# A change to a kernel

A Trainium2 kernel in raw Bass. Each change is traced through the code before it is run; then its result is given, and at the end why.

## The inputs

From the reference program:

~~~python
D_MODEL = 2048
BATCH = 1
SEQ = 256
DEPTH = 2
GRID_W = 64
D_MIX = D_MODEL
N_MIXERS = 4
D_GROUP = D_MIX // N_MIXERS
HEAD_DIM = 64
N_NA_HEADS = D_GROUP // HEAD_DIM
N_RET_HEADS = D_GROUP // HEAD_DIM
N_FFT_GROUPS = 4
FFT_GROUP_DIM = D_GROUP // N_FFT_GROUPS
NA_KH_MAX = 8
NA_KW = 16
RET_CHUNK = 128
CONV_WIDTH = 31
ROPE_BASE = 10000.0
EPS = 1e-6
N_IN_PIECES = 13
D_IN = N_IN_PIECES * D_GROUP
CTX_LEN = 256
N_MIXERS_2 = 2
N_POOL_LAYERS = (DEPTH + N_MIXERS_2 - 1) // N_MIXERS_2
N_MLA_LAYERS = DEPTH // N_MIXERS_2
POOL_WIDTH = D_MODEL
POOL_GROUPS = 4
POOL_GROUP_DIM = POOL_WIDTH // POOL_GROUPS
POOL_WINDOWS = (2, 4, 8, 16)
MLA_HEADS = 16
Q_LORA_RANK = 512
KV_LORA_RANK = 512
QK_NOPE_DIM = 128
QK_ROPE_DIM = 64
V_HEAD_DIM = 128
MLA_WIDTH = MLA_HEADS * V_HEAD_DIM
MLA_IN_WIDTH = Q_LORA_RANK + KV_LORA_RANK + QK_ROPE_DIM + MLA_WIDTH
MLA_SCALE = (QK_NOPE_DIM + QK_ROPE_DIM) ** -0.5
Q_BLOCK = 128
NORM_EPS = 1e-6
_drawn_inputs = setup_inputs
def setup_inputs(seed=0):
    out = dict(first_inputs(seed))
    for name, value in second_inputs(seed + 1).items():
        if name != "x":
            out[name + "_2"] = value
    return out
def setup_inputs(seed=0):
    import zlib
    import numpy as np
    out = dict(_drawn_inputs(seed))
    spreads = {}
    factors = {'norm_g': 8.0,
     'b_ada': 5.537,
     'na_rel_bias': 8.0,
     'conv_b': 8.0,
     'conv_ln_g': 8.0,
     'conv_ln_b': 8.0,
     'final_g': 29.602,
     'ada_b_2': 11.691,
     'pool_b_grp_2': 42.521,
     'mla_q_norm_2': 10.513,
     'post_norm_2': 3.232,
     'pool_scale_2': 4.172,
     'mla_kv_norm_2': 3.258}
    for name, (base, spread) in spreads.items():
        noise = np.random.default_rng([zlib.crc32(name.encode()), seed]).standard_normal(out[name].shape)
        drawn = base * np.exp(spread * noise) if base else spread * noise
        out[name] = __import__('jax').numpy.asarray(drawn.astype(out[name].dtype))
    for name, factor in factors.items():
        out[name] = (out[name] * factor).astype(out[name].dtype)
    return out
~~~

## The kernel

This version passes the check below. Parts that the changes do not touch are left out, as marked.

~~~python
from contextlib import ExitStack
import numpy as np
import concourse.bass as bass
from concourse import mybir
F32 = mybir.dt.float32
F32R = mybir.dt.float32r
ALU = mybir.AluOpType
ACT = mybir.ActivationFunctionType
AX_X = mybir.AxisListType.X
ds = bass.ds
P = 128
D = 2048
KT = D // P
SEQ = 256
TT = SEQ // P
DEPTH = 2
GRP = 512
NCH = GRP // P
# ... lines 19 to 28 left out
RING = 4
SLOT_K = 2
# ... lines 31 to 71 left out
ALL = SEQ + CTX
AT = ALL // P
# ... lines 74 to 76 left out
NOPE, ROPE, VD = 128, 64, 128
# ... lines 78 to 150 left out
def program(nc, x, w_in, w_small, w_out, ada_w, cols_d, rel_d, tab_d, ctx_in, pool_in, pool_grp, pool_out, mla_in,
# ... lines 152 to 154 left out
    with ExitStack() as ctx:
        def sb(name, shape, dt=F32, where=None):
            return (where or ctx).enter_context(nc.sbuf_tensor(name, shape, dt))
        def sem(name):
            return ctx.enter_context(nc.semaphore(name))
# ... lines 160 to 165 left out
        lgam = sb("lgam", [P, 32])
        mod = sb("mod", [P, 2, 48])
# ... lines 168 to 184 stand in the diff
        slab = sb("slab", [P, HEADS * 6 * GRID_W], where=phase_a)
        bm = sb("bm", [P, 6 * GRID_W], where=phase_a)
        sp_ = sb("sp_", [P, 2, TT * SEQ], where=phase_a)
        ptr = sb("ptr", [P, 2, TT * SEQ], where=phase_a)
        dec = sb("dec", [P, TT * SEQ], where=phase_a)
        gt = sb("gt", [P, NCH * SEQ], where=phase_a)
        yh = sb("yh", [P, NCH * SEQ], F32R, where=phase_a)
        yl = sb("yl", [P, NCH * SEQ], F32R, where=phase_a)
        sh = sb("sh", [P, NCH * SEQ], F32R, where=phase_a)
        sl = sb("sl", [P, NCH * SEQ], F32R, where=phase_a)
# ... lines 195 to 207 stand in the diff
        cqh = sb("cqh", [P, NCH, SEQ], F32R)
        cql = sb("cql", [P, NCH, SEQ], F32R)
        vb = sb("vb", [P, 2, AT * 2 * VD])
        krf = sb("krf", [P, ALL])
        rtab = sb("rtab", [P, 2 * SEQ + 2 * P])
# ... lines 213 to 217 left out
            return cols[:, a:a + n]
        def cu(name, i=0, n=1):
# ... lines 220 to 227 stand in the diff
        uv = nq[:, :].rearrange("p (r n) -> p r n", r=2)
        rp = nk[:, :].rearrange("p (r n) -> p r n", r=2)
        u = slab[:, 0:NCH * PADDED].rearrange("p (c t) -> p c t", c=NCH)
        yc = slab[:, NCH * PADDED:NCH * PADDED + NCH * SEQ].rearrange("p (c t) -> p c t", c=NCH)
        slab_v = slab[:, :].rearrange("p (h e c) -> p h e c", h=HEADS, e=6)
# ... lines 233 to 238 stand in the diff
        def bc(a, n):
            return a.unsqueeze(1).broadcast_to([P, n, a.shape[1]])
        x4 = xb[:, :].rearrange("p (t n) -> p t n", t=AT)
        ob = xb[:, :].rearrange("p (k t) -> p k t", k=KT)
        om = xb[:, 0:KT * SEQ].rearrange("p (k t) -> p k t", k=KT)
        free_ = xb[:, KT * SEQ:2 * KT * SEQ]
# ... lines 245 to 247 left out
        ckvr = vb[:, :, :].rearrange("p a n -> p (a n)").rearrange("p (c t) -> p c t", c=NCH)
# ... lines 249 to 253 left out
        rope_c, rope_s, rope_w = rtab[:, 0:SEQ], rtab[:, SEQ:2 * SEQ], rtab[:, 2 * SEQ:2 * SEQ + P]
        idm = rtab[:, 2 * SEQ + P:2 * SEQ + 2 * P]
# ... lines 256 to 261 stand in the diff
            hl_ = [a[:, r, 0:SLOT_K * UQ_W].rearrange("p (k n) -> p k n", k=SLOT_K) for a in (wh, wl)]
            for a, z in ((0, NOPE), (NOPE, NOPE + ROPE)):
                yield (raw[:, :, :, a:z],
                       *(t[:, :, 2 * a:2 * z].rearrange("p k (h n) -> p k h n", h=2) for t in hl_))
        ps = ctx.enter_context(nc.psum_tensor("ps", [P, 8, 512], F32))
        def bank(i, n=1):
            return ps[:, i:i + n, :].rearrange("p b n -> p (b n)")
        w_landed = [sem(f"w_landed{r}") for r in range(RING)]
        w_hi, w_lo, w_used = sem("w_hi"), sem("w_lo"), sem("w_used")
        ada_landed = [sem(f"ada_landed{r}") for r in range(ADA_RING)]
        early_bufs = (nq, nk, nv, rq, rk, rv, rsw, gt)
        early_landed = [sem(f"early_landed{r}") for r in range(len(early_bufs))]
        ada_used = sem("ada_used")
        ada_cols = sem("ada_cols")
        ada_read = sem("ada_read")
        consts_in, x_in, slab_in = sem("consts_in"), sem("x_in"), sem("slab_in")
        set_up = sem("set_up")
        csil_ok = sem("csil_ok")
        dch = sem("dch")
        ach = sem("ach")
        ssq_ok, var_ok, std_ok, rstd_ok, xn_ok = (sem(n) for n in ("ssq_ok", "var_ok", "std_ok", "rstd_ok", "xn_ok"))
        xT_ps, ht_ok, h_hi, h_lo = sem("xT_ps"), sem("ht_ok"), sem("h_hi"), sem("h_lo")
        piece_out = sem("piece_out")
        piece_fin = sem("piece_fin")
        na_scores, na_biased, na_exp, na_probs = (sem("na_" + n) for n in ("scores", "biased", "exp", "probs"))
        na_turned, na_pt, na_pv, na_out = (sem("na_" + n) for n in ("turned", "pt", "pv", "out"))
        rt_lag, rt_dec, rt_scores, rt_p = (sem("rt_" + n) for n in ("lag", "dec", "scores", "p"))
        rt_pv, rt_out, rt_sq, rt_ssq, rt_var, rt_std, rt_done = (
            sem("rt_" + n) for n in ("pv", "out", "sq", "ssq", "var", "std", "done"))
        ft_uv, ft_uv_sb, ft_y, ft_hi, ft_lo = (sem("ft_" + n) for n in ("uv", "uv_sb", "y", "hi", "lo"))
        cv_y, cv_mean, cv_d, cv_sq, cv_var, cv_v, cv_std, cv_n, cv_s, cv_lo = (
            sem("cv_" + n) for n in ("y", "mean", "d", "sq", "var_ps", "v", "std", "n", "s", "lo"))
        cv_hi, cv_tap = sem("cv_hi"), sem("cv_tap")
        small_ok, small_mul = sem("small_ok"), sem("small_mul")
        o_hi, o_lo = sem("o_hi"), sem("o_lo")
        x_back = sem("x_back")
# ... lines 298 to 311 stand in the diff
            sem("a_" + n) for n in ("s", "max", "exp", "p", "T", "pt", "pv", "o", "q", "k", "sw", "rope"))
        y_copied = sem("y_copied")
        p_sc2, a_m1, a_r, a_r1 = sem("p_sc2"), sem("a_m1"), sem("a_r"), sem("a_r1")
# ... lines 315 to 337 left out
        def _(sp):
# ... lines 339 to 345 left out
            with sp.Fori(0, DEPTH) as l:
                for g, (kind, at, s) in enumerate(layer_slots()):
# ... lines 348 to 355 left out
                    dst = w_raw[:, g % RING, :].rearrange("p (o k n) -> p o k n", k=SLOT_K, o=1)
# ... lines 357 to 362 left out
            def load(g, src, width=512, k=SLOT_K):
                sp.wait_ge(w_lo, g + 1)
                dst = w_raw[:, g % RING, 0:k * width].rearrange("p (k n) -> p k n", k=k)
# ... lines 366 to 376 left out
            for kind, i, n, _ in MLA_STAGES:
                for s in range(n):
                    k = slice(SLOT_K * s, SLOT_K * s + SLOT_K)
                    if kind == "kr":
                        sp.wait_ge(w_lo, g + 1)
                        dst = w_raw[:, g % RING, :].rearrange("p (k h n) -> p k h n", k=8, h=2)
# ... lines 383 to 390 left out
            with sp.Fori(0, PAIRS) as p:
                for i in range(4):
# ... lines 393 to 396 left out
                    dst = w_raw[:, r, 0:SLOT_K * w].rearrange("p (k n) -> p k n", k=SLOT_K)
# ... lines 398 to 404 left out
        def _(pool):
# ... lines 406 to 424 left out
            pool.wait_ge(stored, 16)
            for l in range(DEPTH):
# ... lines 427 to 435 left out
                def x_out(q):
                    pool.wait_ge(res_ok, l * 4 + q + 1)
                    a = slice(q * GRP, (q + 1) * GRP)
                    pool.dma_start(save_t[:, :, a], x2[:, :, a]).then_inc(stored, 16)
                for i in range(6 * ADA_SLOTS):
                    if i == ADA_FIRST[OUT_STEP + 1] + ADA_RING:
                        pool.wait_ge(o_lo, l * 8 + 8)
                        pool.wait_ge(stored, 16 + 64 * l)
                        pool.dma_start(x2, save_t).then_inc(x_back, 16)
# ... lines 445 to 447 left out
                    lay, piece = (l, 4 + j) if j < 2 else (l + 1, j - 2)
                    n = 4 * ADA_SLOTS + l * 6 * ADA_SLOTS + i
# ... lines 450 to 469 stand in the diff
                a = slice(q * GRP, (q + 1) * GRP)
# ... lines 471 to 486 stand in the diff
                pe.matmul(dst, ah, bh, start=start, stop=False, skip_group_check=True)
                pe.matmul(dst, al, bh, start=False, stop=False, skip_group_check=True)
                return pe.matmul(dst, ah, bl, start=False, stop=stop, skip_group_check=True)
            def slot(g, count, turned, bank0, k0, first, last, act_h, act_l):
                r = g % RING
                pe.wait_ge(w_lo, count + RING + 1)
                for kk in range(SLOT_K):
                    a, z = first and kk == 0, last and kk == SLOT_K - 1
                    k = k0 + kk
# ... lines 496 to 507 left out
            def ada_columns(n, bank_=7):
                pe.wait_ge(ada_used, (n + 1) * ADA_SLOTS + ADA_RING)
                if not (isinstance(n, int) and n == 0):
                    pe.wait_ge(ada_read, n)
# ... lines 512 to 521 left out
            with pe.Fori(0, DEPTH) as l:
                pe.wait_ge(xn_ok, l + 1)
                for n in range(8):
                    if n == 0:
                        pe.wait_ge(ada_read, l * 6 + 4)
# ... lines 527 to 534 stand in the diff
                    h = t - NA0 - 2
                    if 0 <= h < HEADS:
# ... lines 537 to 667 left out
                for q in range(4):
                    pe.wait_ge(dg_ok, l * 4 + q + 1)
                    if q:
                        pe.wait_ge(row_ok, l * 4 + q)
                    pe.wait_ge(ada_read, l * 6 + ada_made[0])
# ... lines 673 to 677 left out
                    else:
                        pe.wait_ge(res_ok, l * 4 + q - 1)
                    for i in range(BLK):
                        g = (OUT_STEP + 2 * q) * RING + i
                        s = OUT_ORDER[i]
                        if i == RING and OUT_STEP + 2 * q + 1 in ADA_END:
                            mixers(OUT_STEP + 2 * q + 1)
# ... lines 685 to 691 stand in the diff
                pe.matmul(ps[:, 7, :], ones[:, :], diag, start=True, stop=True).then_inc(row_ps, 1)
            def turn_x(n):
                pe.wait_ge(b_xn, n + 1)
                for k in range(KT):
# ... lines 696 to 703 stand in the diff
                pe.wait_ge(w_lo, g + RING + 1)
                for kk in range(SLOT_K):
                    a, z = first and kk == 0, last and kk == SLOT_K - 1
                    for j in range(chunks_):
                        w = slice(kk * 512 + j * P, kk * 512 + (j + 1) * P)
                        b, c = bank0 + j // per, (j % per) * n
                        mm = mm3(ps[:, b, c:c + n], wh[:, r, w], wl[:, r, w], ah[:, k0 + kk, 0:n], al[:, k0 + kk, 0:n],
# ... lines 711 to 724 left out
            for kind, i, n, _ in POOL_STAGES:
                if kind == "u" and i == 0:
                    pe.wait_ge(b_ht, KT - 4)
# ... lines 728 to 751 left out
                else:
                    pe.wait_ge(p_y, i - 1)
                    if i == 2:
                        ada_columns(20, 0)
                        pe.wait_ge(ada_read, 21)
                for s in range(n):
# ... lines 758 to 767 left out
                    else:
                        if i == 0:
                            pe.wait_ge(p_olo, s + 1)
                        slot_N(g, 4 * (i % 2), k0, s == 0, s == n - 1, bh, bl, AT)
# ... lines 772 to 774 left out
            for q in range(4):
                pe.wait_ge(t_dg, q + 1)
                pe.wait_ge(p_y, 4)
                if q:
                    pe.wait_ge(t_row, q)
# ... lines 780 to 786 stand in the diff
                    pe.wait_ge(b_ht, KT + KT - 4)
                elif kind == "cq":
                    pe.wait_ge(b_ht, KT + KT)
                elif kind == "kr":
                    ada_columns(22)
                    pe.wait_ge(ada_read, 23)
# ... lines 793 to 931 left out
            for q in range(4):
                pe.wait_ge(t_dg, 4 + q + 1)
                pe.wait_ge(a_o, MLA_HEADS)
                if q:
                    pe.wait_ge(t_row, 4 + q)
                pe.matmul(ps[:, 0, :], ones[:, :], dgm, start=True, stop=True).then_inc(t_ps, 1)
        @block.scalar
        def _(act):
            made = [0]
            def link(ins):
                made[0] += 1
                ins.then_inc(ach, 1)
                act.wait_ge(ach, made[0])
# ... lines 945 to 947 left out
            for i, n in enumerate(("c", "c2", "cctx")):
                link(act.activation(csil[:, i, :], cl(n, 0, 16), ACT.Silu))
            link(act.activation(small[:, 0:32], cl("logit", 0, 32), ACT.Abs))
            act.activation(small[:, 0:32], small[:, 0:32], ACT.Exp, scale=-1.0).then_inc(csil_ok, 1)
            def his(t, base, turn):
                for i in range(RING):
                    g = t * RING + i
                    act.wait_ge(w_landed[g % RING], turn * 16 + (t + 1) * 16)
                    act.wait_ge(w_used, base + g + 1)
                    act.activation(wh[:, g % RING, :], w_raw[:, g % RING, :], ACT.Copy).then_inc(w_hi, 1)
# ... lines 958 to 975 stand in the diff
                                   ACT.Copy).then_inc(h_hi, 1)
                def pieces_out(t):
                    p = t // 2 - 1
                    name = NAMES[p]
                    src = bank(2 * (p % 2), 2)
                    if name in ("na_q", "na_k", "na_v", "ret_v", "fft_x"):
                        dst = {"na_q": nq, "na_k": nk, "na_v": nv, "ret_v": rv, "fft_x": rsw}[name][:, :]
# ... lines 983 to 985 left out
                        act.activation(dst, src, ACT.Copy, scale=sc).then_inc(piece_out, 1)
                    elif name in ("ret_q", "ret_k"):
                        dst = rq if name == "ret_q" else rk
# ... lines 989 to 992 left out
                        for b in range(4):
                            c = b ^ 1
                            ins = act.activation(rsw[32 * b:32 * b + 32, :], src[32 * c:32 * c + 32, :], ACT.Copy,
                                                 scale=sc)
                        ins.then_inc(piece_out, 1)
                    elif name == "cv_a":
                        act.activation(u[:, :, HALO:HALO + SEQ], src.rearrange("p (c t) -> p c t", c=NCH),
                                       ACT.Copy).then_inc(piece_out, 1)
# ... lines 1001 to 1012 left out
                def mixers(t):
# ... lines 1014 to 1019 stand in the diff
                        act.wait_ge(na_turned, l * HEADS + h + 1)
                        if h >= 2:
                            act.wait_ge(na_pv, l * HEADS + h - 1)
                        act.activation(ptr[:, h % 2, :], ps[:, 5, :], ACT.Copy).then_inc(na_pt, 1)
                    h = t - NA0
                    if 0 <= h < HEADS:
                        act.wait_ge(na_biased, l * HEADS + h + 1)
                        for i in range(TT):
                            s = sp_[:, h % 2, i * SEQ:(i + 1) * SEQ]
                            ins = act.activation(s, s, ACT.Exp, bias=small[:, 46 + i:47 + i],
                                                 accum_out=small[:, 48 + i:49 + i])
# ... lines 1031 to 1036 left out
                    if 0 <= h < HEADS and h % 2:
                        act.wait_ge(rt_out, l * 4 + h // 2 + 1)
                        act.activation(sq_t, o[:, 8 + h // 2, :], ACT.Square).then_inc(rt_sq, 1)
# ... lines 1040 to 1049 left out
                    if t == LN0:
                        act.wait_ge(cv_d, l + 1)
                        act.activation(gt[:, :], yc.rearrange("p c t -> p (c t)"), ACT.Square).then_inc(cv_sq, 1)
                    if t == LN0 + 1:
                        rsqrt_std(cv_v, l + 1, ln_t, cv_std)
                        act.wait_ge(cv_n, l + 1)
                        for c in range(NCH):
                            g_, b_ = cu("ln_g", c), cu("ln_b", c)
                            act.activation(yc[:, c, :], yc[:, c, :], ACT.Silu, bias=b_, scale=g_).then_inc(cv_s, 1)
                        act.wait_ge(cv_s, l * NCH + 4)
                        act.activation(sh[:, :], yc.rearrange("p c t -> p (c t)"), ACT.Copy).then_inc(cv_hi, 1)
                for t in range(STEPS):
# ... lines 1062 to 1065 left out
                    if t in (SMALL_STEP, SMALL_STEP + 1):
                        for i in range(4):
# ... lines 1068 to 1073 left out
                            act.activation(hh[:, k:k + 2, :], o[:, k:k + 2, :], ACT.Copy).then_inc(o_hi, 1)
                    if t >= OUT_STEP and (t - OUT_STEP) % 2 == 0:
                        q = (t - OUT_STEP) // 2
                        act.wait_ge(row_ps, l * 4 + q + 1)
# ... lines 1078 to 1114 stand in the diff
                                   ACT.Copy).then_inc(b_hi, 1)
            def y_out(n, src, dst, t0, q, tiles_):
                act.activation(dst, src, ACT.Copy).then_inc(y_copied, 1)
                act.wait_ge(y_copied, n + 1)
                for t in range(tiles_):
                    ins = act.activation(src[:, t, :], src[:, t, :], ACT.Square,
# ... lines 1121 to 1128 stand in the diff
                    if i:
                        act.wait_ge(p_ps, 4 * i)
                    act.activation(ub[:, :, :], bank4(0, 4), ACT.Copy).then_inc(p_u, 1)
                elif kind == "grp":
# ... lines 1133 to 1138 stand in the diff
                        if s == 6:
                            act.wait_ge(p_grp, 16)
                        elif s == 0:
                            act.wait_ge(p_grp, 12)
                        act.activation(bh[:, 2 * s:2 * s + 2, :], ob[:, 2 * s:2 * s + 2, :], ACT.Copy).then_inc(p_ohi, 1)
                elif kind == "out":
                    q = i - 1
                    act.wait_ge(p_olo, 8)
                    y_out(q, bank4(4 * (q % 2), 4), x4[:, :, q * GRP:(q + 1) * GRP], 24, q, AT)
# ... lines 1148 to 1156 left out
            def tail(n, q, width, row_, off):
                act.wait_ge(t_ps, n + q + 1)
                if q:
                    act.wait_ge(t_mul, off + q * width)
                act.activation(row_, bank(4, 2) if width == 4 else ps[:, 0, :], ACT.Copy).then_inc(t_row, 1)
# ... lines 1162 to 1168 stand in the diff
                    act.activation(ckvr, bank4(0, 4), ACT.Copy).then_inc(m_out, 1)
                    act.wait_ge(m_out, 1)
                    act.activation(sqb, ckvr, ACT.Square).then_inc(m_sq, 1)
                elif kind == "kr":
                    act.wait_ge(w_used, KR0 + RING)
                    act.activation(cqr, bank(4, 2).rearrange("p (c t) -> p c t", c=NCH), ACT.Copy).then_inc(m_out, 1)
                    rsqrt_std(m_var, 1, rs_t, m_std)
                    act.wait_ge(m_out, 2)
                    act.activation(sqb[:, :, 0:SEQ], cqr, ACT.Square).then_inc(m_sq, 1)
                    act.wait_ge(m_n, 1)
                    act.activation(kvh[:, :, :], ckvr, ACT.Copy).then_inc(m_hi, 1)
                elif kind == "g" and i == 0:
                    act.activation(krr, ps[:, 6, :], ACT.Copy).then_inc(m_out, 1)
                    rsqrt_std(m_var, 2, rs_t[:, 0:SEQ], m_std)
                    act.wait_ge(m_n, 2)
# ... lines 1184 to 1189 stand in the diff
                for s in range(n):
                    hi(g, n16=1 + landed_twice(g))
# ... lines 1192 to 1196 left out
            def his_pair(p, which):
                for i in which:
# ... lines 1199 to 1202 left out
                    if i >= 2:
                        act.activation(wh[:, r, :], w_raw[:, r, :], ACT.Copy).then_inc(w_hi, 1)
# ... lines 1205 to 1208 left out
            def q_out(p, b):
                act.wait_ge(w_used, p * 4 + (PAIR0 + 2 + RING))
                act.activation(qm[:, b, :], bank(0, 2)[:, 0:768], ACT.Copy).then_inc(a_q, 1)
            def kv_out(p, b):
                act.wait_ge(w_used, p * 4 + (PAIR0 + 4 + RING))
                act.activation(km[:, b, :], bank(4, 2), ACT.Copy)
                act.activation(vb[:, b, :], bank(6, 2), ACT.Copy).then_inc(a_k, 1)
# ... lines 1216 to 1275 left out
        def _(dve):
            made = [0]
            def link(ins):
                made[0] += 1
                ins.then_inc(dch, 1)
                dve.wait_ge(dch, made[0])
            def ada_slot(buf, landed, land, k, vecs, c0):
                dve.wait_ge(landed, land)
                for v in range(vecs):
# ... lines 1285 to 1287 left out
                    else:
                        ins = dve.scalar_tensor_tensor(ada_acc[:, v, :], buf, c, ada_acc[:, v, :],
                                                       ALU.mult, ALU.add)
                ins.then_inc(ada_used, 1)
            def ada_result(n, kind, half, bias, norm, bank_=7):
# ... lines 1293 to 1295 left out
                ins = dve.tensor_tensor(m, src, bc(bias, 2), ALU.add)
# ... lines 1297 to 1327 left out
            def residual(l, q):
                dve.wait_ge(w_used, l * SLOTS_A + (OUT_STEP + 2 * q + 2) * RING + RING)
                dve.wait_ge(row_ok, l * 4 + q + 1)
                if q == 0:
                    dve.wait_ge(x_back, l * 16 + 16)
                y = bank(2 * (q % 2), 2).rearrange("p (t n) -> p t n", t=TT)
                g_ = gt[:, :].rearrange("p (t n) -> p t n", t=TT)
                if q:
                    dve.wait_ge(res_ok, l * 4 + q)
                dve.tensor_tensor(g_, y, bc(row, TT), ALU.mult).then_inc(gated, 1)
                dve.wait_ge(gated, l * 4 + q + 1)
                m = x2[:, :, q * GRP:(q + 1) * GRP]
                dve.tensor_tensor(m, m, g_, ALU.add).then_inc(res_ok, 1)
            def lo(t, i, base):
                g = t * RING + i
                dve.wait_ge(w_hi, base + g + 1)
# ... lines 1344 to 1350 stand in the diff
            def diag_row(n, src):
                for j in range(4):
                    ins = dve.tensor_scalar(diag[:, j * P:(j + 1) * P], ident, src[:, j:j + 1], None, ALU.mult)
                ins.then_inc(dg_ok, 1)
# ... lines 1355 to 1360 stand in the diff
                    else:
                        v_ = lgam[:, ds(l * per, n)] if name == "lgam" else csil_f[:, ds(l * per, n)]
# ... lines 1363 to 1365 left out
                for n in range(9):
                    if n < 8:
# ... lines 1368 to 1370 left out
                        for kk in range(2):
# ... lines 1372 to 1381 left out
                def rotate(a, n):
                    a = chunks(a)
                    w_ = chunks(rsw)
                    dve.tensor_tensor(a, a, bc(tb("rot_cos"), NCH), ALU.mult).then_inc(rot, 1)
# ... lines 1386 to 1412 left out
                def convolve(first, last):
                    for i in range(first, last):
# ... lines 1415 to 1422 left out
                        else:
                            dve.wait_ge(cv_tap, l * (TAPS * NCH) + i - NCH + 1)
                            ins = dve.scalar_tensor_tensor(yc[:, c, :], u[:, c, tap:tap + SEQ], w_, yc[:, c, :],
# ... lines 1426 to 1522 left out
                for t in range(STEPS):
# ... lines 1524 to 1535 left out
                    if CONV0 <= t < LN0:
                        n = -(-TAPS * NCH // CONV_STEPS)
                        convolve((t - CONV0) * n, min((t - CONV0 + 1) * n, TAPS * NCH))
                        if t == LN0 - 1:
                            dve.wait_ge(cv_tap, l * (TAPS * NCH) + TAPS * NCH)
                            dve.tensor_copy(small[:, 52:53], small[:, 44:45]).then_inc(cv_y, 1)
                    if t == OUT_STEP:
                        for m in range(2):
                            dst = o[:, 12 * m:12 * m + 4, :]
# ... lines 1545 to 1558 left out
                            diag_row(None, mod[:, 0, 32 + 4 * q:36 + 4 * q])
                    if t > OUT_STEP and (t - OUT_STEP) % 2 == 0:
# ... lines 1561 to 1586 stand in the diff
                    if k < KT:
                        if k >= 2:
                            dve.wait_ge(b_lo, n * KT + k - 1)
                        dve.wait_ge(b_T, n * KT + k + 1)
                        for v in range(2):
                            a = slice(v * SEQ, (v + 1) * SEQ)
                            ins = dve.tensor_scalar(buf(k)[:, a], ps[:, k % 8, a], mod[:, v, 16 + k:17 + k],
                                                    mod[:, v, k:k + 1], ALU.mult, ALU.add)
                        ins.then_inc(b_ht, 1)
                    if k:
                        dve.wait_ge(b_hi, n * KT + k)
                        dve.tensor_tensor(bl[:, k - 1, :], buf(k - 1), bh[:, k - 1, :].bitcast(F32),
                                          ALU.subtract).then_inc(b_lo, 1)
            def ada_more(n, vecs):
                if n % ADA_SLOTS:
# ... lines 1602 to 1608 stand in the diff
                    k = 4 * i + c
                    dve.tensor_scalar(ob[:, k, :], ob[:, k, :], cl("p_scale", k), None, ALU.mult).then_inc(p_sc2, 1)
                    dve.wait_ge(p_sc2, k + 1)
                    dve.scalar_tensor_tensor(ob[:, k, :], ps[:, 4 + c, :], cl("b_grp", k), ob[:, k, :], ALU.add,
# ... lines 1613 to 1654 left out
            def y_norm(n, tiles_, t0):
# ... lines 1656 to 1663 left out
                dve.wait_ge(t_gp, n + 1)
            def tail(n, q, v_count, dg, ident_, row_, y, add, width, off):
                if q:
                    dve.wait_ge(t_ps, 4 * n + q)
                for v in range(v_count):
                    for j in range(4):
                        ins = dve.tensor_scalar(dg[:, v * 512 + j * P:v * 512 + (j + 1) * P], ident_,
                                                mod[:, v, 32 + 4 * q + j:33 + 4 * q + j], None, ALU.mult)
                ins.then_inc(t_dg, 1)
                if q == 0:
                    dve.wait_ge(b_std, 2 if n == 0 else 4)
                    link(dve.reciprocal(st[:, 16:16 + width], st[:, 12:12 + width]))
                dve.wait_ge(t_row, 4 * n + q + 1)
                c = slice(q * GRP, (q + 1) * GRP)
                for t in range(width):
                    r_ = row_[:, (t // TT) * 512:(t // TT) * 512 + 512]
                    dve.scalar_tensor_tensor(y[:, t, c], y[:, t, c], st[:, 16 + t:17 + t], r_, ALU.mult,
                                             ALU.mult).then_inc(t_mul, 1)
                if n == 0:
                    dve.wait_ge(t_x, 32 * (q + 1))
                elif q == 0:
                    dve.wait_ge(x_back, 16 * DEPTH + 16)
                for t in range(width):
                    dve.wait_ge(t_mul, off + q * width + t + 1)
                    dst, x_ = add(t, c)
# ... lines 1689 to 1696 stand in the diff
                    ada_result(22, 2, 0, cl("b_ada", 3 * 48 + 32, 8), None)
                    dve.wait_ge(m_ssq, 1)
                    dve.tensor_scalar(rs_t, ps[:, 7, :], 1.0 / LORA, EPS, ALU.mult, ALU.add).then_inc(m_var, 1)
                    dve.wait_ge(m_std, 1)
                    link(dve.reciprocal(rs_t, rs_t))
                    for c in range(NCH):
                        ins = dve.scalar_tensor_tensor(ckvr[:, c, :], ckvr[:, c, :], cl("kv_norm", c), rs_t, ALU.mult,
# ... lines 1704 to 1707 left out
                elif kind == "g" and i == 0:
                    dve.wait_ge(m_ssq, 2)
                    dve.tensor_scalar(rs_t[:, 0:SEQ], ps[:, 7, 0:SEQ], 1.0 / LORA, EPS, ALU.mult,
                                      ALU.add).then_inc(m_var, 1)
                    dve.wait_ge(m_std, 2)
                    link(dve.reciprocal(rs_t[:, 0:SEQ], rs_t[:, 0:SEQ]))
                    for c in range(NCH):
                        ins = dve.scalar_tensor_tensor(cqr[:, c, :], cqr[:, c, :], cl("q_norm", c), rs_t[:, 0:SEQ],
# ... lines 1716 to 1728 left out
            def los_pair(p, which):
                for i in which:
# ... lines 1731 to 1736 left out
                    else:
                        for raw, hi_, lo_ in uq_parts(r):
                            ins = dve.tensor_tensor(lo_, raw, hi_.bitcast(F32), ALU.subtract)
# ... lines 1740 to 1848 left out
    args.append(nc.dram_tensor("x_save", (SEQ, D), F32, kind="Internal").ap())
# ... lines 1850 to 1853 left out
~~~

## The check

Each version is built for the chip and then run in the instruction-level simulator with its race detector on. The run must end, and the outputs must be finite and agree with the reference within bounds. A version can fail by a data race, a semaphore race, a deadlock, NaN or inf, wrong values, a read of memory that it has not written, or a refusal by the build. The simulator fills memory that was never written with NaN and refuses most reads of bytes that still belong to an earlier tile.

## Change 1, to the kernel above

~~~diff
--- before.py
+++ after.py
@@ -168,17 +168,15 @@
         csil = sb("csil", [P, 3, 16])
         ones = sb("ones", [P, P])
         small = sb("small", [P, 64])
+        xb = sb("xb", [P, AT * D])
+        xs = xb[:, 0:KT * SEQ]
+        nq, nk, nv, rq = (xb[:, KT * SEQ + i * NCH * SEQ:KT * SEQ + (i + 1) * NCH * SEQ] for i in range(4))
         phase_a = ExitStack()
         scr = sb("scr", [P, 3, 32], where=phase_a)
         cur = sb("cur", [P, CURW], where=phase_a)
         hh = sb("hh", [P, KT, SEQ], F32R, where=phase_a)
         hl = sb("hl", [P, KT, SEQ], F32R, where=phase_a)
         tab = sb("tab", [P, TABW], where=phase_a)
-        xs = sb("xs", [P, KT * SEQ], where=phase_a)
-        nq = sb("nq", [P, NCH * SEQ], where=phase_a)
-        nk = sb("nk", [P, NCH * SEQ], where=phase_a)
-        nv = sb("nv", [P, TT * GRP], where=phase_a)
-        rq = sb("rq", [P, NCH * SEQ], where=phase_a)
         rk = sb("rk", [P, NCH * SEQ], where=phase_a)
         rv = sb("rv", [P, TT * GRP], where=phase_a)
         rsw = sb("rsw", [P, NCH * SEQ], where=phase_a)
@@ -195,13 +193,11 @@
         phase_a.close()
         bh = sb("bh", [P, KT, ALL], F32R)
         bl = sb("bl", [P, KT, ALL], F32R)
-        xb = sb("xb", [P, AT * D])
         phase_p = ExitStack()
         ub = sb("ub", [P, AT, 512], where=phase_p)
         ph = sb("ph", [P, NCH, ALL], F32R, where=phase_p)
         pl = sb("pl", [P, NCH, ALL], F32R, where=phase_p)
         ptab = sb("ptab", [P, 4 * TT * SEQ], where=phase_p)
-        pid = sb("pid", [P, P], where=phase_p)
         phase_p.close()
         kvh = sb("kvh", [P, NCH, ALL], F32R)
         kvl = sb("kvl", [P, NCH, ALL], F32R)
@@ -220,8 +216,8 @@
             return cur[:, CUR[name][0] + i:CUR[name][0] + i + n]
         csil_f = csil[:, :, :].rearrange("p c k -> p (c k)")
         ident = tb("ident")
-        x2 = xs[:, :].rearrange("p (t n) -> p t n", t=TT)
-        o = xs[:, :].rearrange("p (k t) -> p k t", k=KT)
+        x2 = xs.rearrange("p (t n) -> p t n", t=TT)
+        o = xs.rearrange("p (k t) -> p k t", k=KT)
         chunks = lambda a: a[:, :].rearrange("p (c t) -> p c t", c=NCH)
         tiles = lambda a: a[:, :].rearrange("p (c t) -> p c t", c=TT)
         fx, nv_, rv_ = tiles(rsw), tiles(nv), tiles(rv)
@@ -233,6 +229,7 @@
         norm_t = sp_[:, 0, 0:SEQ]
         sq_t = sp_[:, 1, 0:SEQ]
         ln_t = sp_[:, 0, SEQ:2 * SEQ]
+        turn_d = sp_[:, 1, SEQ:2 * SEQ]
         ht = ptr
         diag = ptr[:, 0, :]
         row = dec[:, :]
@@ -256,6 +253,7 @@
         rq_t = ada_f[:, 2560:2816]
         dg2, rows2 = ptab[:, 0:1024], ptab[:, 1024:2048]
         dgm, rowm = ada_f[:, 1536:2048], ada_f[:, 2048:2560]
+        turn_b = lambda n: vb[:, 1, 0:512] if n else ub[:, 2, :]
         st = small
         def uq_parts(r):
             raw = w_raw[:, r, 0:SLOT_K * UQ_W].rearrange("p (k h n) -> p k h n", k=SLOT_K, h=2)
@@ -298,14 +296,15 @@
         dg_ok, row_ps, row_ok = sem("dg_ok"), sem("row_ps"), sem("row_ok")
         mod_ok, rot, halo, na_sum, gated, dch_l = (sem(n) for n in ("mod_ok", "rot", "halo", "na_sum", "gated", "dch_l"))
         cur_ok = sem("cur_ok")
-        res_ok, x_saved = sem("res_ok"), sem("x_saved")
-        fin_n, fin_x, stored = sem("fin_n"), sem("fin_x"), sem("stored")
+        res_ok, ssum_ok = sem("res_ok"), sem("ssum_ok")
+        fin_x, stored = sem("fin_x"), sem("stored")
         b_in, b_ssq, b_var, b_std, b_rstd, b_xn, b_T, b_ht, b_hi, b_lo = (
             sem("b_" + n) for n in ("in", "ssq", "var", "std", "rstd", "xn", "T", "ht", "hi", "lo"))
         p_u, p_ps, p_hi, p_lo, p_gate, p_grp, p_ohi, p_olo, p_y, p_sc = (
             sem("p_" + n) for n in ("u", "ps", "hi", "lo", "gate", "grp", "ohi", "olo", "y", "sc"))
-        t_gp, t_dg, t_ps, t_row, t_x, t_mul, t_add, t_save = (
-            sem("t_" + n) for n in ("gp", "dg", "ps", "row", "x", "mul", "add", "save"))
+        t_gp, t_dg, t_ps, t_row, t_x, t_mul, t_add = (
+            sem("t_" + n) for n in ("gp", "dg", "ps", "row", "x", "mul", "add"))
+        tabs_in = sem("tabs_in")
         m_out, m_sq, m_ssq, m_var, m_std, m_n, m_hi, m_lo, m_kr = (
             sem("m_" + n) for n in ("out", "sq", "ssq", "var", "std", "n", "hi", "lo", "kr"))
         a_s, a_max, a_exp, a_p, a_T, a_pt, a_pv, a_o, a_q, a_k, a_sw, a_rope = (
@@ -450,20 +449,19 @@
                     ada_load(n, lay, piece, i % ADA_SLOTS, n)
                 for q in range(len(X_OUT_AT), 4):
                     x_out(q)
+            save_v, ctx_v = (a.rearrange("(t p) n -> p t n", p=P) for a in (x_save, ctx_in))
+            pool.wait_ge(res_ok, 4 * DEPTH)
+            pool.dma_start(x4[:, TT:AT, :], ctx_v).then_inc(b_in, 16)
+            pool.dma_start(rtab[:, :], rope_tab_d).then_inc(tabs_in, 16)
+            pool.dma_start(ptab[:, :], pool_tab_d).then_inc(tabs_in, 16)
             pool.wait_ge(fin_x, 4)
             pool.wait_ge(stored, 16 + 64 * DEPTH)
-            save_v, ctx_v = (a.rearrange("(t p) n -> p t n", p=P) for a in (x_save, ctx_in))
             pool.dma_start(save_v, x2).then_inc(stored, 16)
-            pool.wait_ge(stored, 32 + 64 * DEPTH)
-            pool.wait_ge(row_ok, 4 * DEPTH + 4)
-            pool.dma_start(x4[:, 0:TT, :], save_v).then_inc(b_in, 16)
-            pool.dma_start(x4[:, TT:AT, :], ctx_v).then_inc(b_in, 16)
-            pool.dma_start(ptab[:, :], pool_tab_d).then_inc(b_in, 16)
-            pool.dma_start(pid[:, :], rope_tab_d[:, 2 * SEQ + P:2 * SEQ + 2 * P]).then_inc(b_in, 16)
             for i in range(6 * ADA_SLOTS):
                 j = i // ADA_SLOTS
                 ada_load(ADA_POOL0 + i, *((2, 4 + j) if j < 2 else (3, j - 2)), i % ADA_SLOTS, ADA_POOL0 + i)
             pool.wait_ge(p_sc, 1)
+            pool.wait_ge(stored, 32 + 64 * DEPTH)
             for q in range(4):
                 if q:
                     pool.wait_ge(t_add, 4 * q)
@@ -471,16 +469,16 @@
                 pool.dma_start(ub[:, 0:TT, :], save_v[:, :, a]).then_inc(t_x, 16)
                 pool.dma_start(ub[:, TT:AT, :], ctx_v[:, :, a]).then_inc(t_x, 16)
             pool.wait_ge(t_add, 16)
-            pool.dma_start(save_v, x4[:, 0:TT, :]).then_inc(t_save, 16)
-            pool.dma_start(rtab[:, :], rope_tab_d).then_inc(t_save, 16)
+            pool.dma_start(save_v, x4[:, 0:TT, :]).then_inc(stored, 16)
             for i in range(2 * ADA_SLOTS):
                 n = ADA_MLA0 + i
                 ada_load(n, 3, 4 + i // ADA_SLOTS, i % ADA_SLOTS, n)
             pool.wait_ge(p_olo, 16)
+            pool.wait_ge(stored, 48 + 64 * DEPTH)
             pool.dma_start(x4[:, 0:TT, :], save_v).then_inc(x_back, 16)
             pool.wait_ge(t_add, 16 + 8)
             pool.dma_start(out.rearrange("(t p) n -> p t n", p=P), x4[:, 0:TT, :]).then_inc(stored, 16)
-            pool.wait_ge(stored, 48 + 64 * DEPTH)
+            pool.wait_ge(stored, 64 + 64 * DEPTH)
         @block.tensor
         def _(pe):
             def mm3(dst, ah, al, bh, bl, start, stop):
@@ -527,8 +525,9 @@
                     for kk in range(2):
                         for t in range(TT):
                             k = 2 * n + kk
-                            mm = pe.transpose(ps[:, n, kk * SEQ + t * P:kk * SEQ + (t + 1) * P],
-                                              x2[:, t, k * P:(k + 1) * P], ident)
+                            mm = pe.matmul(ps[:, n, kk * SEQ + t * P:kk * SEQ + (t + 1) * P],
+                                           x2[:, t, k * P:(k + 1) * P], turn_d[:, t * P:(t + 1) * P],
+                                           start=True, stop=True)
                     mm.then_inc(xT_ps, 1)
                 ada_made = [4]
                 def mixers(t):
@@ -685,7 +684,6 @@
                         if q == 0:
                             pe.wait_ge(o_lo, l * 8 + i + 1)
                         slot(g, l * SLOTS_A + g, False, 2 * (q % 2), SLOT_K * s, i == 0, i == BLK - 1, hh, hl)
-            pe.wait_ge(fin_n, 1)
             for q in range(4):
                 pe.wait_ge(dg_ok, 4 * DEPTH + q + 1)
                 pe.wait_ge(row_ok, 4 * DEPTH + q)
@@ -696,8 +694,8 @@
                     if k >= 8:
                         pe.wait_ge(b_ht, n * KT + k - 7)
                     for t in range(AT):
-                        mm = pe.transpose(ps[:, k % 8, t * P:(t + 1) * P], x4[:, t, k * P:(k + 1) * P],
-                                          idm if n else pid[:, :])
+                        mm = pe.matmul(ps[:, k % 8, t * P:(t + 1) * P], x4[:, t, k * P:(k + 1) * P],
+                                       turn_b(n)[:, t * P:(t + 1) * P], start=True, stop=True)
                     mm.then_inc(b_T, 1)
             def slot_T(g, bank0, k0, first, last, ah, al, n, chunks_=NCH, per=1):
                 r = g % RING
@@ -780,7 +778,6 @@
                 for v in range(2):
                     mm = pe.matmul(ps[:, 4 + v, :], ones[:, :], dg2[:, v * 512:(v + 1) * 512], start=True, stop=True)
                 mm.then_inc(t_ps, 1)
-            pe.wait_ge(t_save, 32)
             turn_x(1)
             for kind, i, n, _ in MLA_STAGES:
                 if kind == "ckv":
@@ -958,18 +955,24 @@
             def rsqrt_std(sem_in, n, dst, sem_out):
                 act.wait_ge(sem_in, n)
                 act.activation(dst, dst, ACT.Sqrt).then_inc(sem_out, 1)
+            def squares(n, q):
+                act.wait_ge(ssq_ok, n)
+                for t in range(TT):
+                    ins = act.activation(sp_[:, t, :], x2[:, t, q * GRP:(q + 1) * GRP], ACT.Square,
+                                         accum_out=small[:, 53 + 4 * t + q:54 + 4 * t + q])
+                ins.then_inc(ssq_ok, 1)
             act.wait_ge(x_in, 16)
+            for q in range(4):
+                if q == 0:
+                    for t in range(TT):
+                        ins = act.activation(sp_[:, t, :], x2[:, t, 0:GRP], ACT.Square,
+                                             accum_out=small[:, 53 + 4 * t:54 + 4 * t])
+                    ins.then_inc(ssq_ok, 1)
+                else:
+                    squares(q, q)
             with act.Fori(0, DEPTH) as l:
                 base = l * SLOTS_A
-                act.wait_ge(ada_read, l * 6 + 4)
-                for t in range(TT):
-                    act.activation(bank(4 * t, 4), x2[:, t, :], ACT.Square,
-                                   accum_out=small[:, 40 + t:41 + t]).then_inc(ssq_ok, 1)
                 rsqrt_std(var_ok, l + 1, small[:, 42:44], std_ok)
-                act.wait_ge(rstd_ok, l + 1)
-                act.wait_ge(stored, l * 64 + 16)
-                act.activation(x2[:, 0, :], x2[:, 0, :], ACT.Copy, scale=small[:, 44:45])
-                act.activation(x2[:, 1, :], x2[:, 1, :], ACT.Copy, scale=small[:, 45:46]).then_inc(xn_ok, 1)
                 for n in range(8):
                     act.wait_ge(ht_ok, l * 8 + n + 1)
                     act.activation(hh[:, 2 * n:2 * n + 2, :].rearrange("p k t -> p (k t)"), ht[:, n % 2, :],
@@ -1014,6 +1017,8 @@
                     h = t - NA0 - 2
                     if 0 <= h < HEADS and h % 2:
                         act.wait_ge(na_pv, l * HEADS + h + 1)
+                        if h == 1:
+                            act.wait_ge(stored, l * 64 + 16)
                         act.activation(o[:, 4 + h // 2, :], ps[:, 6, 0:SEQ], ACT.Copy).then_inc(na_out, 1)
                     h = t - NA0 - 1
                     if 0 <= h < HEADS:
@@ -1078,37 +1083,38 @@
                         if q:
                             act.wait_ge(res_ok, l * 4 + q)
                         act.activation(row, ps[:, 7, :], ACT.Copy).then_inc(row_ok, 1)
+                        if q:
+                            squares(l * 4 + (4 + q - 1), q - 1)
                 act.wait_ge(res_ok, l * 4 + 4)
-            for t in range(TT):
-                act.activation(bank(4 * t, 4), x2[:, t, :], ACT.Square,
-                               accum_out=small[:, 40 + t:41 + t]).then_inc(ssq_ok, 1)
+                squares(l * 4 + 7, 3)
+            def squares_b(n, q, dst):
+                if n == 0 and q == 0:
+                    act.wait_ge(ssq_ok, 4 * DEPTH + 4)
+                else:
+                    act.wait_ge(b_ssq, n * 4 + q)
+                for t in range(AT):
+                    ins = act.activation(dst[:, t, :], x4[:, t, q * GRP:(q + 1) * GRP], ACT.Square,
+                                         accum_out=small[:, 24 + 4 * t + q:25 + 4 * t + q])
+                ins.then_inc(b_ssq, 1)
             rsqrt_std(var_ok, DEPTH + 1, small[:, 42:44], std_ok)
-            act.wait_ge(rstd_ok, DEPTH + 1)
-            act.wait_ge(stored, 64 * DEPTH + 16)
-            act.activation(x2[:, 0, :], x2[:, 0, :], ACT.Copy, scale=small[:, 44:45])
-            act.activation(x2[:, 1, :], x2[:, 1, :], ACT.Copy, scale=small[:, 45:46]).then_inc(fin_n, 1)
             for q in range(4):
                 act.wait_ge(row_ps, 4 * DEPTH + q + 1)
                 if q:
                     act.wait_ge(fin_x, q)
                 act.activation(row, ps[:, 7, :], ACT.Copy).then_inc(row_ok, 1)
+                if q == 1:
+                    act.wait_ge(b_in, 16)
+                if q:
+                    squares_b(0, q - 1, ub)
+            act.wait_ge(fin_x, 4)
+            squares_b(0, 3, ub)
             def hi(g, n16=1):
                 r = g % RING
                 act.wait_ge(w_landed[r], 16 * (g // RING + n16))
                 act.wait_ge(w_used, g + 1)
                 act.activation(wh[:, r, :], w_raw[:, r, :], ACT.Copy).then_inc(w_hi, 1)
             def norm_tokens(n):
-                for t in range(AT):
-                    act.activation(bank(4 * (t % 2), 4), x4[:, t, :], ACT.Square,
-                                   accum_out=st[:, 8 + t:9 + t]).then_inc(b_ssq, 1)
-                    act.wait_ge(b_ssq, n * AT + t + 1)
                 rsqrt_std(b_var, n + 1, st[:, 12:16], b_std)
-                act.wait_ge(b_rstd, n + 1)
-                if n:
-                    act.wait_ge(t_save, 32)
-                for t in range(AT):
-                    ins = act.activation(x4[:, t, :], x4[:, t, :], ACT.Copy, scale=st[:, 16 + t:17 + t])
-                ins.then_inc(b_xn, 1)
                 for k in range(KT):
                     act.wait_ge(b_ht, n * KT + k + 1)
                     act.activation(bh[:, k, :], (ub[:, k % 2, :] if n == 0 else vb[:, 0, (k % 2) * 512:(k % 2 + 1) * 512]),
@@ -1121,8 +1127,6 @@
                                          accum_out=st[:, t0 + 4 * t + q:t0 + 4 * t + q + 1])
                 ins.then_inc(p_y, 1)
             bank4 = lambda i, n: bank(i, n).rearrange("p (t n) -> p t n", t=n)
-            act.wait_ge(b_in, 64)
-            act.wait_ge(row_ok, 4 * DEPTH + 4)
             norm_tokens(0)
             def pool_extras(kind, i):
                 if kind == "gate":
@@ -1133,6 +1137,8 @@
                     for c in range(NCH):
                         act.wait_ge(p_ps, 4 * i + c + 1)
                         act.activation(ph[:, c, :], ps[:, c, :], ACT.Copy).then_inc(p_hi, 1)
+                    if i == 0:
+                        act.wait_ge(stored, 32 + 64 * DEPTH)
                     act.activation(ob[:, 4 * i:4 * i + 4, :], bank4(4, 4), ACT.Silu).then_inc(p_gate, 1)
                 elif kind == "out" and i == 0:
                     for s in range(8):
@@ -1162,7 +1168,11 @@
             rsqrt_std(p_sc, 1, st[:, 12:16], b_std)
             for q in range(4):
                 tail(0, q, 4, rows2, 0)
+                if q:
+                    act.wait_ge(t_add, 4 * q)
+                    squares_b(1, q - 1, pl)
             act.wait_ge(t_add, 16)
+            squares_b(1, 3, pl)
             norm_tokens(1)
             def mla_extras(kind, i):
                 if kind == "cq":
@@ -1184,6 +1194,8 @@
                     act.activation(cqh[:, :, :], cqr, ACT.Copy).then_inc(m_hi, 1)
                 else:
                     j = i - 1
+                    if j == 0:
+                        act.wait_ge(stored, 48 + 64 * DEPTH)
                     act.activation(om[:, 4 * j:4 * j + 4, :], bank((0, 2, 4, 0)[j], 2).rearrange("p (c t) -> p c t", c=4),
                                    ACT.Silu).then_inc(m_out, 1)
             for kind, i, n, _ in MLA_STAGES:
@@ -1344,7 +1356,10 @@
                 dve.tensor_tensor(wl[:, g % RING, :], w_raw[:, g % RING, :], wh[:, g % RING, :].bitcast(F32),
                                   ALU.subtract).then_inc(w_lo, 1)
             def rstd_of_x(n):
-                dve.wait_ge(ssq_ok, 2 * n + 2)
+                dve.wait_ge(ssq_ok, 4 * n + 4)
+                dve.tensor_reduce(small[:, 40:42], small[:, 53:61].rearrange("p (t q) -> p t q", q=4), AX_X,
+                                  ALU.add).then_inc(ssum_ok, 1)
+                dve.wait_ge(ssum_ok, n + 1)
                 dve.tensor_scalar(small[:, 42:44], small[:, 40:42], 1.0 / D, EPS, ALU.mult, ALU.add).then_inc(var_ok, 1)
                 dve.wait_ge(std_ok, n + 1)
                 dve.reciprocal(small[:, 44:46], small[:, 42:44]).then_inc(rstd_ok, 1)
@@ -1355,6 +1370,11 @@
             with dve.Fori(0, DEPTH) as l:
                 base = l * SLOTS_A
                 rstd_of_x(l)
+                dve.wait_ge(rstd_ok, l + 1)
+                for t in range(TT):
+                    ins = dve.tensor_scalar(turn_d[:, t * P:(t + 1) * P], ident, small[:, 44 + t:45 + t], None,
+                                            ALU.mult)
+                ins.then_inc(xn_ok, 1)
                 for name, (a, src, per, shift, n) in CUR.items():
                     if src:
                         v_ = cols[:, ds(l * per + (COLS[src] + shift), n)]
@@ -1561,26 +1581,33 @@
                         residual(l, (t - OUT_STEP) // 2 - 1)
                 residual(l, 3)
                 assert linked[0] == LINKS, linked
-            rstd_of_x(DEPTH)
             for q in range(4):
                 if q:
                     dve.wait_ge(row_ps, 4 * DEPTH + q)
                 diag_row(None, cl("final_g", 4 * q, 4))
                 if q == 0:
-                    dve.wait_ge(fin_n, 1)
+                    rstd_of_x(DEPTH)
+                    dve.wait_ge(rstd_ok, DEPTH + 1)
                 dve.wait_ge(row_ok, 4 * DEPTH + q + 1)
-                m = x2[:, :, q * GRP:(q + 1) * GRP]
-                dve.tensor_tensor(m, m, bc(row, TT), ALU.mult).then_inc(fin_x, 1)
+                for t in range(TT):
+                    m = x2[:, t, q * GRP:(q + 1) * GRP]
+                    ins = dve.scalar_tensor_tensor(m, m, small[:, 44 + t:45 + t], row, ALU.mult, ALU.mult)
+                ins.then_inc(fin_x, 1)
             def lo_of(g, width=SLOT_K * 512):
                 r = g % RING
                 dve.wait_ge(w_hi, g + 1)
                 dve.tensor_tensor(wl[:, r, 0:width], w_raw[:, r, 0:width], wh[:, r, 0:width].bitcast(F32),
                                   ALU.subtract).then_inc(w_lo, 1)
             def h_of(n):
-                dve.wait_ge(b_ssq, n * AT + AT)
+                dve.wait_ge(b_ssq, n * 4 + 4)
+                link(dve.tensor_reduce(st[:, 8:12], st[:, 24:40].rearrange("p (t q) -> p t q", q=4), AX_X, ALU.add))
                 dve.tensor_scalar(st[:, 12:16], st[:, 8:12], 1.0 / D, EPS, ALU.mult, ALU.add).then_inc(b_var, 1)
                 dve.wait_ge(b_std, 1 if n == 0 else 3)
                 dve.reciprocal(st[:, 16:20], st[:, 12:16]).then_inc(b_rstd, 1)
+                dve.wait_ge(b_rstd, n + 1)
+                for t in range(AT):
+                    ins = dve.tensor_scalar(turn_b(n)[:, t * P:(t + 1) * P], idm, st[:, 16 + t:17 + t], None, ALU.mult)
+                ins.then_inc(b_xn, 1)
                 dve.wait_ge(mod_ok, 6 if n == 0 else 8)
                 buf = lambda k: ub[:, k % 2, :] if n == 0 else vb[:, 0, (k % 2) * 512:(k % 2 + 1) * 512]
                 for k in range(KT + 1):
@@ -1602,7 +1629,7 @@
                     dve.wait_ge(ada_used, n + ADA_RING)
                 r, turn = (n - ADA_EARLY) % ADA_RING, (n - ADA_EARLY) // ADA_RING
                 ada_slot(ada_raw[:, r, :], ada_landed[r], 16 * (turn + 1), n % ADA_SLOTS, vecs, csil[:, 1, :])
-            dve.wait_ge(b_in, 64)
+            dve.wait_ge(tabs_in, 32)
             h_of(0)
             def grp_out(i):
                 for c in range(NCH):
@@ -1689,8 +1716,7 @@
                     dve.tensor_tensor(dst, y[:, t, c], x_, ALU.add).then_inc(t_add, 1)
             y_norm(0, AT, 24)
             for q in range(4):
-                tail(0, q, 2, dg2, pid[:, :], rows2, x4, lambda t, c: (x4[:, t, c], ub[:, t, :]), AT, 0)
-            dve.wait_ge(t_save, 32)
+                tail(0, q, 2, dg2, idm, rows2, x4, lambda t, c: (x4[:, t, c], ub[:, t, :]), AT, 0)
             h_of(1)
             def mla_extras(kind, i):
                 if kind == "kr":
~~~

### Trace

**Step 1. Inventory.**
- Allocation: `xb` (32 KiB) moves ahead of `phase_a`. `xs` is its low half and `nq, nk, nv, rq` its high half; the separate tensors and `pid` go.
- Names: `turn_d = sp_[:, 1, SEQ:2*SEQ]`; `turn_b` is `ub[:, 2, :]` or `vb[:, 1, 0:512]`.
- Semaphores: `ssum_ok`, `tabs_in` come; `x_saved`, `fin_n`, `t_save` go.
- Pool: ctx, `rtab`, `ptab` load after `res_ok` 8; the reload of `x4[:, 0:TT]` goes; `stored` totals shift.
- PE: transposes become matmuls against scaled diagonals; the `fin_n` and `t_save` waits go.
- ACT: `squares` per 512 columns into `small[:, 53:61]`, `squares_b` into `small[:, 24:40]`; the in-place scalings and their `stored` waits go; waits come before writes of `o`, `ob`, `om`.
- DVE: reduces, diagonals, and a fused final `scalar_tensor_tensor` on `x2`.

**Step 2. Do later tensors move?** With B the old `phase_a` base, the old order was `bh`, `bl` at B..B+64 KiB, `xb` to B+96, `ub` at B+96. The new order is `xb` B..B+32, `bh`, `bl` to B+96, `ub` at B+96 again. `phase_a` loses 16 + 4·4 = 32 KiB, exactly what `xb` takes. Dropping `pid` adds nothing. No growth, so no space question.

**Step 3. Is the new transpose right?** `pe.matmul(ps..., x2[:, t, k*P:(k+1)*P], turn_d[:, t*P:(t+1)*P], start=True, stop=True)` gives x.T times diag(rstd), [128 dims, 128 tokens], scaled per token. Both operands are F32 in SBUF and 128 partitions. Each output is a single complete group, so `start=True` clearing the bank's bits loses no sum. Layer 0, n=0: bank 0, columns 0..511 in four pieces; n=7 fills bank 7, guarded by the kept `ada_read` wait.

**Step 4. Do the `ssq_ok` counts close?** Setup: q=0 gives 1; `squares(1,1)`, `(2,2)`, `(3,3)` give 4. `rstd_of_x(0)` waits 4. In layer 0, q=1 runs `squares(4,0)`, then 5, 6, and `squares(7,3)`, making 8. Layer 1 gives 12, and `rstd_of_x(2)` waits 12. `squares_b(0,0)` waits 4·2+4 = 12. The sum over `small[:, 53:61]` as (t q) matches column `53 + 4*t + q`. `ssum_ok`, `std_ok` and `rstd_ok` each reach n+1. Counts agree.

**Step 5. Can a square overwrite a live `turn_d`?** `sp_[:, 1, :]` is the junk output. The setup writes end at `ssq_ok` 4, before DVE writes `turn_d`; PE reads it after `xn_ok`. The late squares follow `res_ok`, which follows that layer's PE work by `w_used`. Ordered.

**Step 6. `b_ssq` and the diagonals for pool/MLA.** For n=0, each `squares_b(0, q-1, ub)` follows `fin_x` q, and ctx is covered by `b_in` 16. After four, `b_ssq` is 4, as `h_of(0)` waits. For n=1, the waits are 4..7 and `h_of(1)` waits 8. For n=0, the `ub[:, 2, :]` diagonal is written after the last junk write. `vb[:, 1, 0:512]` lies on `rows2` (both start 4 KiB into the range B+120..B+128), whose last DVE read precedes `t_add` 16. `idm` comes from `rtab`, covered by `tabs_in` 32. These close.

**Step 7. Do early loads hit live bytes?** `x4[:, TT:AT, :]` lands on `nq..rq` after `res_ok` 8, when the mixers are finished. `rtab`, `ptab` and the `ub` squares overlap parts of `phase_a` whose position depends on `CURW` and `TABW`, which are left out. Overlap with `diag` or `row` stays unknown.

**Step 8. Where did the guards against overwriting `x2` during stores go?** The passing code had two `stored` waits before in-place scaling. In the layer, ACT now waits `stored` ≥ l·64+16 at head 1 before `o[:, 4]`; the remaining first writers of `o` are partly left out. Pool/MLA: `ob` is written after `stored` 32+64·DEPTH, `om` after 48+64·DEPTH; the DMAs counted are the two `save_v` stores. Those two match their readers.

**Step 9. And the final norm?** The removed line is `act.wait_ge(stored, 64 * DEPTH + 16)`, i.e. 144. What does it cover? `x_out(q)` waits `res_ok` l·4+q+1 and issues `pool.dma_start(save_t[:, :, a], x2[:, :, a]).then_inc(stored, 16)`. For l=1 the four DMAs read every quarter of `x2` and carry `stored` from 80 to 144. They do run in the last layer: pool itself waits 16+64·DEPTH = 144.

The new writer is DVE: `ins = dve.scalar_tensor_tensor(m, m, small[:, 44 + t:45 + t], row, ALU.mult, ALU.mult)` with `m = x2[:, t, q * GRP:(q + 1) * GRP]`.

**Step 10. Does any chain carry 144 to that write?** For q=0, DVE runs `diag_row`, then `rstd_of_x(2)` (waits `ssq_ok` 12, `ssum_ok` 3, `std_ok` 3), `rstd_ok` 3, then `row_ok` 9. ACT provides `ssq_ok` 12 after `res_ok` 8, `std_ok` 3 after `var_ok`, and `row_ok` 9 after `row_ps` 9; `ssum_ok` and `rstd_ok` are DVE's own. PE provides `row_ps` after `dg_ok` 9 and `row_ok` 8. None waits on layer 1's stores. ACT's highest loop wait is 1·64+16 = 80; pool's loop wait is also 80. Pool's wait for 144 stands after `pool.wait_ge(fin_x, 4)`, after all four overwrites.

Could `b_in` 16 order it? ACT takes it only at q=1, so quarter 0 is overwritten without it. For later quarters it is a later DMA on the same queue, and the Trainium skill's DMA page states that issue on one queue orders no completion; only an earlier DMA's own full semaphore count does. `res_ok` 8 orders DVE before the DMA's issue, not the DMA's read before the next write. For q=3, `x_out(3)` is issued after `res_ok` 8 and DVE's write of that quarter has no tie to its end. The read and write of the same SBUF bytes are unordered.

**Step 11. Does the damage matter to values?** The bytes saved are replaced by `pool.dma_start(save_v, x2)`, issued after `fin_x` 4 and `stored` 144, so `x_save` ends right. Wrong values or NaN are not expected from this; a deadlock is not either, since removing a wait adds none, and the `stored` totals 144, 160, 176, 192 line up.

**Step 12. Weighing.** The only concrete fault is the final DVE overwrite of `x2` against layer 1's `x_out` reads, with no wait on `stored` 144 before it. It is absent from every printed chain and is met before the pool phase. The layout unknowns of step 7 would also be races. The forecast is a data race report, with a small chance that a left-out line supplies the order.

Verdict before the run: it fails with a data race (chance of passing: 10 in 100).

### Result

The version passed the check.

## Why change 1 passed

A near version read memory that it had not written, or went out of bounds:

~~~text
RuntimeError: Attempt to read data for sbuf tensor xb (id: 40) accessed memory that's potentially conflicting with
  - xs (line 157, 
~~~

From that version to this one:

~~~diff
--- before.py
+++ after.py
@@ -169,6 +169,8 @@
         ones = sb("ones", [P, P])
         small = sb("small", [P, 64])
+        xb = sb("xb", [P, AT * D])
+        xs = xb[:, 0:KT * SEQ]
+        nq, nk, nv, rq = (xb[:, KT * SEQ + i * NCH * SEQ:KT * SEQ + (i + 1) * NCH * SEQ] for i in range(4))
         phase_a = ExitStack()
-        xs = sb("xs", [P, KT * SEQ], where=phase_a)
         scr = sb("scr", [P, 3, 32], where=phase_a)
         cur = sb("cur", [P, CURW], where=phase_a)
@@ -176,8 +178,4 @@
         hl = sb("hl", [P, KT, SEQ], F32R, where=phase_a)
         tab = sb("tab", [P, TABW], where=phase_a)
-        nq = sb("nq", [P, NCH * SEQ], where=phase_a)
-        nk = sb("nk", [P, NCH * SEQ], where=phase_a)
-        nv = sb("nv", [P, TT * GRP], where=phase_a)
-        rq = sb("rq", [P, NCH * SEQ], where=phase_a)
         rk = sb("rk", [P, NCH * SEQ], where=phase_a)
         rv = sb("rv", [P, TT * GRP], where=phase_a)
@@ -194,5 +192,4 @@
         sl = sb("sl", [P, NCH * SEQ], F32R, where=phase_a)
         phase_a.close()
-        xb = sb("xb", [P, AT * D])
         bh = sb("bh", [P, KT, ALL], F32R)
         bl = sb("bl", [P, KT, ALL], F32R)
@@ -220,6 +217,6 @@
         csil_f = csil[:, :, :].rearrange("p c k -> p (c k)")
         ident = tb("ident")
-        x2 = xs[:, :].rearrange("p (t n) -> p t n", t=TT)
-        o = xs[:, :].rearrange("p (k t) -> p k t", k=KT)
+        x2 = xs.rearrange("p (t n) -> p t n", t=TT)
+        o = xs.rearrange("p (k t) -> p k t", k=KT)
         chunks = lambda a: a[:, :].rearrange("p (c t) -> p c t", c=NCH)
         tiles = lambda a: a[:, :].rearrange("p (c t) -> p c t", c=TT)
~~~

The near version kept `xs` as its own tensor in `phase_a` and allocated `xb` after `phase_a.close()`. The reload `pool.dma_start(x4[:, 0:TT, :], save_v)` before the pool phase is gone, so `squares_b(0, ...)` and the first transposes read x through `x4`, a view of `xb`, while DVE had written it through `x2`. The message names exactly that pair: a read of `xb` conflicting with `xs`. The passing lines `xb = sb("xb", [P, AT * D])` and `xs = xb[:, 0:KT * SEQ]` make both one tensor, and `xb` now stands outside `phase_a`.

The other weak place is the final DVE write of `x2` against layer 1's `x_out` reads, now without a wait on `stored` 144. The context load is issued behind all four stores on the same Pool queue. ACT waits `b_in` 16 at q = 1, before `row_ok` 11, which DVE needs for quarters 2 and 3. The Trainium skill's DMA page says that when a later descriptor of one queue of one engine completes, an earlier one has finished reading. Quarters 0 and 1 are likely covered the same way by later ada loads that DVE consumes; the values of `X_OUT_AT` are left out. No run isolates this second point.

On a chip. No chip run of this version is shown, and a pass in the simulator leaves that open.

The trace in hindsight. Step 10 went wrong. It dismissed `b_in` 16 because "issue on one queue orders no completion". The hazard is an overwrite after a DMA's read, and the skill's DMA page grants that case: a later descriptor's completion on one engine's queue shows the earlier read finished, though not the earlier write. The step also claimed that q = 3 "has no tie". The printed ACT loop puts `act.wait_ge(b_in, 16)` at q = 1, ahead of the row copies for q = 2 and 3, and DVE waits `row_ok` for each quarter. It did not ask whether ada loads behind `x_out(q)`, whose landing DVE waits for in `ada_slot`, cover quarters 0 and 1. Step 12's "absent from every printed chain" falls with it for quarters 2 and 3; for quarters 0 and 1 the printed lines do not settle it.

Step 2 counted bytes of `xb` and `xs` but did not check the name under which x is written and then read once the reload is removed. That is the near version's fault.

To carry over. When a reload is removed so that data stays in place, check that writer and reader use one tensor. When a completion wait before an overwrite goes, check whether a later DMA on the same queue, already awaited, shows the earlier source read finished, engine by engine.
